# A change to a kernel

A Trainium2 kernel in Tile. Each change is traced through the code before it is run; then its result is given, and at the end why.

## The inputs

From the reference program:

~~~python
D_MODEL = 1024
BATCH = 1
SEQ = 4096
DEPTH = 2
DEC_BATCH = 1
DEC_SEQ = 32
PAST_LEN = 1024
CHUNK = 64
N_EVEN = (DEPTH + 1) // 2
N_ODD = DEPTH // 2
EPS = 1e-6
D_A = D_MODEL // 2
CONV_W = 31
CONV_PAD = CONV_W - 1
H_B = 4
DK_B = D_MODEL // 16
DV_B = D_MODEL // 8
D_BK = H_B * DK_B
D_BV = H_B * DV_B
GATE_RANK = 16
GATE_TAU = 16.0
GLA_CHUNK = CHUNK
D_C = D_MODEL
POOL_WINDOWS = (2, 4, 8, 16)
N_POOL_GROUPS = 4
POOL_GW = D_C // N_POOL_GROUPS
POOL_PAD = 15
EV_SPLITS = (D_A, 2 * D_A, 3 * D_A, 3 * D_A + D_BK, 3 * D_A + 2 * D_BK,
             3 * D_A + 2 * D_BK + D_BV, 3 * D_A + 2 * D_BK + 2 * D_BV)
EV_IN = 3 * D_A + 2 * D_BK + 2 * D_BV + GATE_RANK
kernel_name = "hybrid_conv_gla_pool_streaming_step"
_drawn_inputs = setup_inputs
def setup_inputs(seed: int = 0) -> dict:
    key = jax.random.key(seed)
    ks = jax.random.split(key, 25)
    def nrm(k, shape, s):
        return jax.random.normal(k, shape, jnp.float32) * s
    return {
        "x_prompt": nrm(ks[0], (BATCH, SEQ, D_MODEL), 1.0),
        "x_sample": nrm(ks[1], (DEC_BATCH, DEC_SEQ, D_MODEL), 1.0),
        "c_prompt": nrm(ks[2], (BATCH, D_MODEL), 1.0),
        "c_sample": nrm(ks[3], (DEC_BATCH, D_MODEL), 1.0),
        "state_conv": nrm(ks[4], (N_EVEN, DEC_BATCH, CONV_PAD, D_A), 0.5),
        "state_gla": nrm(ks[5], (N_EVEN, DEC_BATCH, H_B, DK_B, DV_B), 1.0),
        "state_pool": nrm(ks[6], (N_ODD, DEC_BATCH, POOL_PAD, D_C), 1.0),
        "norm_g": 1.0 + nrm(ks[7], (DEPTH, D_MODEL), 0.05),
        "ada_w": nrm(ks[8], (DEPTH, D_MODEL, 3 * D_MODEL), 0.5 * D_MODEL ** -0.5),
        "ada_b": nrm(ks[9], (DEPTH, 3 * D_MODEL), 0.02),
        "ev_w_in": nrm(ks[10], (N_EVEN, D_MODEL, EV_IN), D_MODEL ** -0.5),
        "ev_conv_w": nrm(ks[11], (N_EVEN, CONV_W, D_A), CONV_W ** -0.5),
        "ev_conv_b": nrm(ks[12], (N_EVEN, D_A), 0.02),
        "ev_ln_g": 1.0 + nrm(ks[13], (N_EVEN, D_A), 0.05),
        "ev_ln_b": nrm(ks[14], (N_EVEN, D_A), 0.02),
        "ev_gate_w2": nrm(ks[15], (N_EVEN, GATE_RANK, D_BK), GATE_RANK ** -0.5),
        "ev_gate_b": nrm(ks[16], (N_EVEN, D_BK), 0.1),
        "ev_head_g": 1.0 + nrm(ks[17], (N_EVEN, D_BV), 0.05),
        "ev_w_out": nrm(ks[18], (N_EVEN, D_A + D_BV, D_MODEL), (D_A + D_BV) ** -0.5),
        "od_w_in": nrm(ks[19], (N_ODD, D_MODEL, 2 * D_C), D_MODEL ** -0.5),
        "od_group_w": nrm(ks[20], (N_ODD, N_POOL_GROUPS, POOL_GW, POOL_GW), POOL_GW ** -0.5),
        "od_group_b": nrm(ks[21], (N_ODD, D_C), 0.02),
        "od_scale": 1.0 + nrm(ks[22], (N_ODD, D_C), 0.1),
        "od_w_out": nrm(ks[23], (N_ODD, D_C, D_MODEL), D_C ** -0.5),
        "final_g": 1.0 + nrm(ks[24], (D_MODEL,), 0.05),
    }
def setup_inputs(seed=0):
    import zlib
    import numpy as np
    out = dict(_drawn_inputs(seed))
    spreads = {}
    factors = {'state_pool': 2.959,
     'ev_conv_b': 8.0,
     'ev_ln_g': 8.0,
     'ev_ln_b': 49.28,
     'ev_head_g': 8.0,
     'od_group_b': 8.0,
     'od_scale': 2.885}
    for name, (base, spread) in spreads.items():
        noise = np.random.default_rng([zlib.crc32(name.encode()), seed]).standard_normal(out[name].shape)
        drawn = base * np.exp(spread * noise) if base else spread * noise
        out[name] = jnp.asarray(drawn.astype(out[name].dtype))
    for name, factor in factors.items():
        out[name] = (out[name] * factor).astype(out[name].dtype)
    return out
~~~

## The kernel

This version passes the check below. Parts that the changes do not touch are left out, as marked.

~~~python
from contextlib import ExitStack
import concourse.bass as bass
import concourse.tile as tile
from concourse import mybir
from concourse.masks import make_identity
from concourse._compat import with_exitstack
F32 = mybir.dt.float32
F32R = mybir.dt.float32r
BF16 = mybir.dt.bfloat16
U8 = mybir.dt.uint8
AF = mybir.ActivationFunctionType
ALU = mybir.AluOpType
PSUM = bass.MemoryType.PSUM
P = 128
D = 1024
KT = D // P
TB = 384
EPS = 1e-6
CW = 31
CP = CW - 1
PP = 15
WINS = (2, 4, 8, 16)
TAU = 1.0 / 16.0
SLOT = 2112
@with_exitstack
def trunk(
    ctx: ExitStack,
    tc: tile.TileContext,
    x_prompt, x_sample, c_prompt, c_sample, state_conv, state_gla, state_pool,
# ... lines 30 to 33 left out
):
    nc = tc.nc
    L = x_prompt.shape[1]
    NS = x_sample.shape[1]
    class Blk:
        pass
    blocks = []
# ... lines 41 to 50 left out
    for i, b in enumerate(blocks):
        b.i = i
        b.n = b.np + b.ns
        b.last = b.ns > 0
        b.subs = [(c, P, 0) for c in range(0, b.np, P)]
        if b.ns:
# ... lines 57 to 60 left out
    NB = len(blocks)
    LB = blocks[-1]
    assert LB.np % P == 0 and LB.np > 0 and L % P == 0
    def rows(ap_p, ap_s, blk, c0, n, seq):
        if seq:
            return ap_s[0, 0:n, :]
        return ap_p[0, blk.start + c0:blk.start + c0 + n, :]
    cst = ctx.enter_context(tc.tile_pool(name="cst", bufs=1))
    wp = ctx.enter_context(tc.tile_pool(name="wp", bufs=12))
    hp = ctx.enter_context(tc.tile_pool(name="hp", bufs=12))
    stg = ctx.enter_context(tc.tile_pool(name="stg", bufs=2))
    sm = ctx.enter_context(tc.tile_pool(name="sm", bufs=3))
    pp = ctx.enter_context(tc.tile_pool(name="pp", bufs=1, space=PSUM))
    turn = {"m": 0, "t": 0}
    def mm(shape, name):
        t = pp.tile(shape, F32, tag=f"m{turn['m']}", name=name, bufs=2)
        turn["m"] = (turn["m"] + 1) % 3
        return t
    def trt(shape, name):
        t = pp.tile(shape, F32, tag=f"t{turn['t']}", name=name, bufs=1)
        turn["t"] = (turn["t"] + 1) % 2
        return t
    def dr(shape, name):
        return tc.dram_tile(shape, F32, name=name)
    hfD = [dr([P, KT, b.n], f"hfD{b.i}") for b in blocks]
    gluD = [dr([P, 2, CP + b.n + (CP if b.last else 0)], f"gluD{b.i}") for b in blocks]
    cvD = [[dr([P, b.n], f"cvD{b.i}_{c}") for c in range(4)] for b in blocks]
    sgD = [dr([P, 4, b.n], f"sgD{b.i}") for b in blocks]
# ... lines 89 to 93 left out
    def split_w(w, st, nk, n):
        nc.scalar.activation(w[:, 0], st, AF.Copy)
        nc.vector.tensor_tensor(out=w[:, 1], in0=st, in1=w[:, 0].bitcast(F32), op=ALU.subtract)
    def wslot(name):
        return wp.tile([P, SLOT], F32R, tag="w", name=name)
    def load_wB(src, name, pool=None):
        st = stg.tile([P, KT, P], F32, tag="st", name=f"st_{name}")
        nc.sync.dma_start(st, src)
        t = wslot(f"w_{name}") if pool is None else pool.tile([P, 2 * KT * P], F32R, tag="wx", name=f"w_{name}", bufs=4)
        w = t[:, 0:2 * KT * P].rearrange("p (s k n) -> p s k n", s=2, k=KT)
        split_w(w, st, KT, P)
        return w
    def load_wA(src, name, n):
        st = stg.tile([P, 2, n], F32, tag="st", name=f"st_{name}")
        nc.sync.dma_start(st, src)
        t = wslot(f"w_{name}")
        w = t[:, 0:4 * n].rearrange("p (s k n) -> p s k n", s=2, k=2)
        split_w(w, st, 2, n)
        return w
    def split_h(src, n, name, hi_act, xpool=None):
        if xpool is None:
            h = hp.tile([P, 2, TB], F32R, tag="h", name=name)
        else:
            h = xpool[0].tile([P, 2, TB], F32R, tag="hx", name=name, bufs=xpool[1])
        if hi_act:
            nc.scalar.activation(h[:, 0, :n], src, AF.Copy)
        else:
            nc.vector.tensor_copy(h[:, 0, :n], src)
        nc.vector.tensor_tensor(out=h[:, 1, :n], in0=src, in1=h[:, 0, :n].bitcast(F32), op=ALU.subtract)
        return h
    PASS = ((0, 0), (0, 1), (1, 0))
    PIN = {"on": False}
    def mmul(*args, **kw):
        ins = nc.tensor.matmul(*args, **kw)
        if PIN["on"]:
            tc.keep_in_program_order(ins)
    def mtr(*args):
        ins = nc.tensor.transpose(*args)
        if PIN["on"]:
            tc.keep_in_program_order(ins)
    EARLY = (0, 1, 2, 3, 4, 5, 6, 7)
    LATE = (6, 7, 0, 1, 2, 3, 4, 5)
    def gemm_B(ps, w, h, n, ks=EARLY):
        m = 0
        for k in ks:
            for (wi, hi) in PASS:
                mmul(ps[:, :n], w[:, wi, k, :], h[k][:, hi, :n], start=(m == 0), stop=(m == 3 * KT - 1))
                m += 1
    def gemm_A(ps, h, c0, n, wf, cols, ks=EARLY):
        m = 0
        for k in ks:
            for (hi, wi) in PASS:
                mmul(ps[:n, :cols], h[k][:, hi, c0:c0 + n], wf(k, wi), start=(m == 0), stop=(m == 3 * KT - 1))
                m += 1
    def rstd_pool(out, ss, n, m, inv, name):
        t = sm.tile([P, m], F32, tag=f"rt{m}", name=f"rt_{name}")
        nc.gpsimd.tensor_scalar(out=t[:n], in0=ss, scalar1=inv, scalar2=EPS, op0=ALU.mult, op1=ALU.add)
        nc.gpsimd.tensor_tensor(out=out, in0=t[:n], in1=mhalf[:n, 0:m], op=ALU.pow)
    ident = cst.tile([P, P], F32, name="ident")
    make_identity(nc, ident)
    mhalf = cst.tile([P, 16], F32, name="mhalf")
    nc.gpsimd.memset(mhalf, -0.5)
    trif = hp.tile([P, P], F32, tag="h", name="trif")
# ... lines 157 to 159 left out
    tri = cst.tile([P, 2, P], U8, name="tri")
    for j in range(2):
        nc.vector.tensor_copy(tri[:, j, :], trif)
    scm = cst.tile([P, TB], F32, name="scm")
# ... lines 164 to 166 left out
    ones = cst.tile([P, 1], F32, name="ones")
    nc.gpsimd.memset(ones, 1.0)
    cinv = cst.tile([P, 16], F32, name="cinv")
    for t in range(16):
        nc.gpsimd.memset(cinv[:, t:t + 1], 1.0 / (t + 1))
    NR = 114
    R_C, R_AB, R_NG, R_CB, R_LG, R_LB, R_HG, R_GRB, R_SC, R_GB = 0, 16, 64, 80, 84, 88, 92, 96, 104, 112
    cv = cst.tile([P, P], F32, name="cv")
    cs = cst.tile([P, KT, 2], F32, name="cs")
    mod = [cst.tile([P, 2, 24], F32, name=f"mod{l}") for l in range(2)]
    gsc = [cst.tile([P, 2, 8], F32, name=f"gsc{l}") for l in range(2)]
    gbs = cst.tile([P, 8], F32, name="gbs")
    cwt = cst.tile([P, 4, CW], F32, name="cwt")
    stc = cst.tile([P, 4, CP], F32, name="stc")
    ust = cst.tile([P, 8, PP], F32, name="ust")
    gw2 = cst.tile([48, 256], F32R, name="gw2")
    rs1 = cst.tile([P, gt], F32, name="rs1")
    def ada_cols(l, c0, ps, nm):
        m0 = c0 // P
        nc.vector.tensor_tensor(
            out=mod[l][:, :, m0:m0 + nm].rearrange("p s m -> p m s"), in0=ps,
            in1=cv[:, R_AB + 24 * l + m0:R_AB + 24 * l + m0 + nm].unsqueeze(2).to_broadcast([P, nm, 2]),
            op=ALU.add)
    def ada_pe(l, c0, aw, pool):
        ps = trt([2, 256], f"ps_ar{l}_{c0}")
        for k in range(KT):
            nc.tensor.matmul(ps, cs[:, k, :], aw[:, k, :], start=(k == 0), stop=(k == KT - 1))
        r = pool.tile([2, 256], F32, tag="ar", name=f"ar{l}_{c0}", bufs=1)
        nc.scalar.activation(r, ps, AF.Copy)
        ps = trt([P, 2, 2], f"ps_ac{l}_{c0}")
        for m in range(2):
            nc.tensor.transpose(ps[:, m, :], r[:, m * P:(m + 1) * P], ident[:2, :2])
        ada_cols(l, c0, ps, 2)
    def ada_acc(acc, first, w, k):
        for s in range(2):
            if first:
                nc.vector.tensor_scalar(out=acc[:, s, :], in0=w, scalar1=cs[:, k, s:s + 1], scalar2=None, op0=ALU.mult)
            else:
                nc.vector.scalar_tensor_tensor(out=acc[:, s, :], in0=w, scalar=cs[:, k, s:s + 1], in1=acc[:, s, :],
                                               op0=ALU.mult, op1=ALU.add)
    def ada_sum(l, c0, acc, n, pool):
# ... lines 208 to 213 left out
        else:
            for s in range(2):
                br = pool.tile([1, n], F32, tag="br", name=f"br{l}_{c0}{s}", bufs=1)
# ... lines 217 to 222 left out
    def ada_dve(l, c0, aw, pool):
        acc = pool.tile([P, 2, 256], F32, tag="acc", name=f"acc{l}_{c0}", bufs=1)
        for k in range(KT):
            ada_acc(acc, k == 0, aw[:, k, :], k)
        list(ada_sum(l, c0, acc, 256, pool))
    def ada_back(l, c0, pool, gap=0):
        acc = pool.tile([P, 2, 512], F32, tag="acc", name=f"acc{l}_{c0}", bufs=1)
        for kp in range(4):
            st = stg.tile([P, 2, 512], F32, tag="st", name=f"aw{l}_{c0}{kp}")
            nc.sync.dma_start(st, ada_w[l].rearrange("(k p) n -> p k n", p=P)[:, 2 * kp:2 * kp + 2, c0:c0 + 512])
            for q in range(2):
                ada_acc(acc, kp == 0 and q == 0, st[:, q, :], 2 * kp + q)
            for _ in range(gap):
                yield
        yield from ada_sum(l, c0, acc, 512, pool)
        yield
    def ada_scale(l):
        nc.vector.scalar_tensor_tensor(
            out=gsc[l], in0=mod[l][:, :, 8:16], scalar=1.0,
            in1=cv[:, R_NG + 8 * l:R_NG + 8 * l + 8].unsqueeze(1).to_broadcast([P, 2, 8]),
            op0=ALU.add, op1=ALU.mult)
    def prepB(blk, xpool=None):
        hs = []
        for kp in range(4):
            hf = stg.tile([P, 2, TB], F32, tag="st", name=f"hfB{blk.i}_{kp}")
            nc.sync.dma_start(hf[:, :, :blk.n], hfD[blk.i][:, 2 * kp:2 * kp + 2, :])
            for q in range(2):
                hs.append(split_h(hf[:, q, :blk.n], blk.n, f"hB{blk.i}_{kp}{q}", True,
                                  (xpool, 2) if kp == 3 and xpool is not None else None))
        return hs
    odin = od_w_in[0].rearrange("(k p) n -> p k n", p=P)
    spT = cst.tile([P, 8, 16], F32, name="spT")
    folds = {}
    def fold_load(g):
        wv = wp.tile([P, KT, 256], F32, tag="w", name=f"wvf{g}")
        nc.sync.dma_start(wv, odin[:, :, g * 256:(g + 1) * 256])
        gw = hp.tile([P, 2, 256], F32, tag="h", name=f"gw{g}")
        nc.sync.dma_start(gw, od_group_w[0, g].rearrange("(k p) n -> p k n", p=P))
        folds[g] = wv, gw
    def fold(g):
        wv, gw = folds[g]
        wT = wp.tile([P, 2, D], F32, tag="w", name=f"wvT{g}")
# ... lines 265 to 271 left out
        wo = wp.tile([P, KT, 256], F32, tag="w", name=f"wvo{g}")
# ... lines 273 to 286 left out
        for m in range(2):
            j = 2 * g + m
            nc.vector.tensor_scalar(out=ust[:, j, :], in0=ps[:, m, 0:PP], scalar1=cv[:, R_SC + j:R_SC + j + 1],
                                    scalar2=None, op0=ALU.mult)
        yield
    win = ev_w_in[0].rearrange("(k p) n -> p k n", p=P)
    def load_x(blk, src, pool):
        xs = []
        for i, (c0, n, seq) in enumerate(blk.subs):
            xt = pool.tile([P, D], F32, tag="x", name=f"x_{blk.i}_{i}", bufs=3)
            nc.sync.dma_start(xt[:n], src(blk, i, c0, n, seq))
            xs.append(xt)
        return xs
    def modT(blk, xs, l, k, pool, tag, lname):
        ps = trt([P, TB], f"pst_{lname}{blk.i}_{k}")
        for (c0, n, seq), xt in zip(blk.subs, xs):
            nc.tensor.transpose(ps[:, c0:c0 + n], xt[:n, k * P:(k + 1) * P], ident[:n, :n])
        hf = pool.tile([P, TB], F32, tag=tag, name=f"hf_{lname}{blk.i}_{k}")
        for (c0, n, seq) in blk.segs:
            nc.scalar.activation(hf[:, c0:c0 + n], ps[:, c0:c0 + n], AF.Identity,
                                 scale=gsc[l][:, seq, k:k + 1], bias=mod[l][:, seq, k:k + 1])
        return hf
    def conv(items):
        for (out, src, c, w) in items:
            nc.vector.tensor_scalar(out=out[:, :w], in0=src[:, 0:w], scalar1=cwt[:, c, 0:1],
                                    scalar2=cv[:, R_CB + c:R_CB + c + 1], op0=ALU.mult, op1=ALU.add)
        for j in range(1, CW):
            for (out, src, c, w) in items:
                nc.vector.scalar_tensor_tensor(out=out[:, :w], in0=src[:, j:j + w], scalar=cwt[:, c, j:j + 1],
                                               in1=out[:, :w], op0=ALU.mult, op1=ALU.add)
    def conv_store(blk, co, c):
        nc.sync.dma_start(cvD[blk.i][c][:, 0:blk.np], co[:, 0:blk.np])
        if blk.last:
            nc.sync.dma_start(cvD[blk.i][c][:, blk.np:blk.n], co[:, blk.np + CP:blk.n + CP])
    GW = TB + CP
    a2ctx = ExitStack()
    a2 = a2ctx.enter_context(tc.tile_pool(name="A2", bufs=2, reuse_waits="tile", side="right"))
    with tc.tile_pool(name="A", bufs=2, reuse_waits="tile") as ap_:
        vc = hp.tile([P, P], F32, tag="h", name="vc")
        nc.sync.dma_start(vc[0:8, :], c_prompt[0].rearrange("(r p) -> r p", p=P))
        nc.sync.dma_start(vc[8:16, :], c_sample[0].rearrange("(r p) -> r p", p=P))
        vr = hp.tile([P, P], F32, tag="h", name="vr")
# ... lines 329 to 339 left out
        for i, c0 in enumerate((0, 1024, 256, 1280, 512, 1536, 768, 1792)):
            aw = wp.tile([P, KT, 256], F32, tag="w", name=f"aw0_{c0}")
# ... lines 342 to 345 left out
        spr = stg.tile([PP, D], F32, tag="st", name="spr")
# ... lines 347 to 352 left out
        def prep0_load(blk):
            xs = load_x(blk, xsrc0, ap_)
            for i, ((c0, n, seq), xt) in enumerate(zip(blk.subs, xs)):
                junk = ap_.tile([P, D], BF16, tag="junk", name=f"junk{blk.i}_{i}", bufs=1)
                ss = sm.tile([P, 1], F32, tag="ss", name=f"ss{blk.i}_{i}")
                nc.scalar.activation(junk[:n], xt[:n], AF.Square, accum_out=ss[:n])
                r = sm.tile([P, 1], F32, tag="r", name=f"r{blk.i}_{i}")
                rstd_pool(r[:n], ss[:n], n, 1, 1.0 / D, f"{blk.i}_{i}")
                nc.scalar.activation(xt[:n], xt[:n], AF.Copy, scale=r[:n])
            return xs
        def prep0(blk, xs, k):
            hf = modT(blk, xs, 0, k, ap_, "hf", "a")
            nc.sync.dma_start(hfD[blk.i][:, k, :], hf[:, :blk.n])
            return split_h(hf[:, :blk.n], blk.n, f"h0_{blk.i}_{k}", True, (ap_, 3) if k >= 6 else None)
        xs = prep0_load(blocks[0])
        for c0 in range(0, 1024, 256):
# ... lines 369 to 375 left out
        gwf = hp.tile([48, 256], F32, tag="h", name="gwf")
        for q in range(3):
            nc.sync.dma_start(gwf[16 * q:16 * q + 16, :], ev_gate_w2[0])
        gwh = hp.tile([48, 256], F32R, tag="h", name="gwh")
# ... lines 380 to 382 left out
        cw_r = hp.tile([CW, 512], F32, tag="h", name="cw_r")
        nc.sync.dma_start(cw_r, ev_conv_w[0])
        sc_r = hp.tile([CP, 512], F32, tag="h", name="sc_r")
# ... lines 386 to 403 left out
        def load_B(idx):
            e = bord[idx]
            if e[0] == "wv":
                kp = e[1]
                wBn[e[0], kp] = load_wv(kp)
            else:
                wBn[e[0], e[1]] = load_wB(win[:, :, e[2]:e[2] + P], f"{e[0]}{e[1]}")
        def load_wv(kp):
            st = stg.tile([P, 2, 528], F32, tag="st", name=f"st_wv{kp}")
            nc.sync.dma_start(st[:, :, 0:512], win[:, 2 * kp:2 * kp + 2, 2048:2560])
            nc.sync.dma_start(st[:, :, 512:528], win[:, 2 * kp:2 * kp + 2, 3072:3088])
            t = wslot(f"w_wv{kp}")
            w = t.rearrange("p (s k n) -> p s k n", s=2, k=2)
            split_w(w, st, 2, 528)
            return w
        back = [lambda c0=c0: list(ada_back(0, c0, ap_)) for c0 in (2048, 2560)]
        quota = -(-len(back) // (NB - 1))
        ghal = ap_.tile([P, 4, CP], F32, name="ghal", bufs=1)
# ... lines 422 to 425 left out
        for blk in blocks:
# ... lines 427 to 430 left out
            for idx, (kind, c, col) in enumerate(order):
                if blk.i == 0:
                    wA[kind, c] = load_wB(win[:, :, col:col + P], f"a{kind}{c}")
                if idx == 2 and blk.i + 1 < NB:
                    xs = prep0_load(blocks[blk.i + 1])
                if idx == 4 and blk.last:
                    hB = prepB(blocks[0])
                if 3 <= idx < 11 and blk.i + 1 < NB:
                    nxt.append(prep0(blocks[blk.i + 1], xs, idx - 3))
                ps = mm([P, TB], f"psA{blk.i}_{idx}")
                gemm_B(ps, wA[kind, c], hs, n, LATE if idx == len(order) - 1 else EARLY)
                if kind == "glu":
                    th = ap_.tile([P, TB], F32, tag="th", name=f"th{blk.i}_{c}")
                    nc.scalar.activation(th[:, :n], ps[:, :n], AF.Tanh, scale=0.5)
                    sig[c] = th
                elif kind == "val":
                    av = ap_.tile([P, TB], F32, tag="av", name=f"av{blk.i}_{c}")
                    nc.scalar.activation(av[:, :n], ps[:, :n], AF.Copy, scale=0.5)
                    g = a2.tile([P, GW], F32, tag="g", name=f"g{blk.i}_{c}", bufs=4)
# ... lines 450 to 454 left out
                    for (c0, m, seq) in blk.segs:
# ... lines 456 to 460 left out
                        off += m
                    if not blk.last:
                        nc.vector.tensor_copy(ghal[:, c, :], g[:, TB:TB + CP])
                    w = off - CP
# ... lines 465 to 468 left out
                    if blk.last:
                        for (a, dst) in ((blk.np, ncv_p), (off - CP, ncv_s)):
                            ps2 = trt([P, P], f"ps_ncv{c}_{a}")
                            nc.tensor.transpose(ps2[:CP, :], g[:, a:a + CP], ident)
                            o = ap_.tile([CP, P], F32, tag="ncv", name=f"ncv{c}_{a}")
                            nc.vector.tensor_copy(o, ps2[:CP, :])
                            nc.sync.dma_start(dst[0, 0, :, c * P:(c + 1) * P], o)
                else:
                    sgt = ap_.tile([P, TB], F32, tag="sgt", name=f"sgt{blk.i}_{c}")
                    nc.scalar.activation(sgt[:, :n], ps[:, :n], AF.Silu)
                    nc.sync.dma_start(sgD[blk.i][:, c, :], sgt[:, :n])
                if blk.last:
                    load_B(idx)
            for _ in range(quota):
# ... lines 483 to 485 left out
            for (g, c, w) in convs:
                items.append((a2.tile([P, TB], F32, tag="co", name=f"co{blk.i}_{c}"), g, c, w))
# ... lines 488 to 491 left out
    class PrepC:
        def __init__(self, blk, pool, xpool, tag):
            self.blk, self.pool, self.tag = blk, pool, tag
            n = blk.n
            self.cvt = pool.tile([P, 4, TB], F32, tag="cv", name=f"cvC{blk.i}", bufs=1)
            for c in range(4):
                nc.sync.dma_start(self.cvt[:, c, :n], cvD[blk.i][c])
            self.hs = [None] * 8
            self.xn = {}
            self.xpool = xpool
            if xpool is not None:
                self.ybt = xpool.tile([P, 2, TB], F32, tag="ybt", name=f"ybtC{blk.i}", bufs=1)
                nc.sync.dma_start(self.ybt[:, :, :n], ybD[blk.i][:, 2:4, :])
            self.yb((0, 1))
        def yb(self, heads):
            blk, n = self.blk, self.blk.n
            for h in heads:
                if h >= 2 and self.xpool is not None:
                    yb = self.ybt[:, h - 2, :]
                else:
                    yb = stg.tile([P, TB], F32, tag="st", name=f"ybC{blk.i}_{h}")
                    nc.sync.dma_start(yb[:, :n], ybD[blk.i][:, h, :])
                self.hs[4 + h] = split_h(yb[:, :n], n, f"hC{blk.i}_{4 + h}", True,
                                         (self.xpool, 2) if h >= 2 and self.xpool is not None else None)
        def ps(self, shape, name):
            return trt(shape, name) if self.tag is None else pp.tile(shape, F32, tag=self.tag, bufs=2, name=name)
        def ln(self, i):
            if i >= len(self.blk.subs):
                return
            c0, m, seq = self.blk.subs[i]
            nm = f"{self.blk.i}_{i}"
            ps = self.ps([P, 512], f"psln{nm}")
            for c in range(4):
                mtr(ps[:m, c * P:(c + 1) * P], self.cvt[:, c, c0:c0 + m], ident)
            st = sm.tile([P, 6], F32, tag="bns", name=f"bns{nm}")
            nc.vector.bn_stats(st[:m], ps[:m])
            mv = sm.tile([P, 2], F32, tag="bna", name=f"bna{nm}")
            nc.vector.bn_aggr(mv[:m], st[:m])
            r = sm.tile([P, 1], F32, tag="r", name=f"rC{nm}")
            rstd_pool(r[:m], mv[:m, 1:2], m, 1, 1.0, f"C{nm}")
            t = self.pool.tile([P, 512], F32, tag="xn", name=f"xn{nm}", bufs=3)
            nc.vector.tensor_scalar(out=t[:m], in0=ps[:m], scalar1=mv[:m, 0:1], scalar2=r[:m],
                                    op0=ALU.subtract, op1=ALU.mult)
            self.xn[i] = t
        def back(self, c):
            blk, n = self.blk, self.blk.n
            sgt = self.pool.tile([P, TB], F32, tag="sg", name=f"sgC{blk.i}_{c}", bufs=2)
            nc.sync.dma_start(sgt[:, :n], sgD[blk.i][:, c, :])
            ps = self.ps([P, TB], f"pslb{blk.i}_{c}")
            for i, (c0, m, seq) in enumerate(blk.subs):
                mtr(ps[:, c0:c0 + m], self.xn[i][:m, c * P:(c + 1) * P], ident[:m, :m])
            ya = self.pool.tile([P, TB], F32, tag="ya", name=f"ya{blk.i}_{c}", bufs=1)
            nc.scalar.activation(ya[:, :n], ps[:, :n], AF.Silu, scale=cv[:, R_LG + c:R_LG + c + 1],
                                 bias=cv[:, R_LB + c:R_LB + c + 1])
            nc.vector.tensor_tensor(out=ya[:, :n], in0=ya[:, :n], in1=sgt[:, :n], op=ALU.mult)
            self.hs[c] = split_h(ya[:, :n], n, f"hC{blk.i}_{c}", True)
    wout = ev_w_out[0].rearrange("(k p) n -> p k n", p=P)
    wC = {}
    def load_C(idx):
        nh, kp = idx // 4, idx % 4
        wC[nh, kp] = load_wA(wout[:, 2 * kp:2 * kp + 2, nh * 512:(nh + 1) * 512], f"c{nh}{kp}", 512)
    PIN["on"] = True
    with ExitStack() as bctx:
        bp = bctx.enter_context(tc.tile_pool(name="B", bufs=1, reuse_waits="tile"))
        a2ctx.close()
        b1ctx = ExitStack()
        b1 = b1ctx.enter_context(tc.tile_pool(name="B1", bufs=1, reuse_waits="tile"))
        b1.tile([P, 2, TB], F32R, tag="hx", name="hx_first", bufs=2)
        attm = []
        for r in range(4):
            t = bp.tile([P, 2, P], F32, name=f"attm{r}")
            nc.vector.memset(t, 0.0)
            attm.append(t)
        Sinit = bp.tile([P, 2, P], F32, tag="Sr", name="Sr_init", bufs=2)
        nc.vector.memset(Sinit, 0.0)
        exinit = bp.tile([P, 2, 4], F32, tag="ex2", name="ex2_init", bufs=2)
        nc.vector.memset(exinit, 1.0)
        G = {"S": Sinit, "ex2": exinit, "col": 3}
        class Rec:
            def __init__(self, blk, qt, kt, vt, g, fsc, ex2):
                self.blk, self.qt, self.kt, self.vt, self.g, self.fsc, self.ex2 = blk, qt, kt, vt, g, fsc, ex2
                self.St, self.po, self.on, self.kA, self.ku = {}, {}, {}, {}, {}
            def sub(self, i):
                c0, m, seq = self.blk.subs[i]
                return c0, m, seq, f"{self.blk.i}_{i}"
            def att(self, i):
                if i >= len(self.blk.subs):
                    return
                c0, m, seq, nm = self.sub(i)
                pa = [pp.tile([P, 2, P], F32, tag=("m1", "m1", "m2")[i], bufs=2, name=f"psat{nm}{par}") for par in range(2)]
                for j in range(2):
                    for par in range(2):
                        r0 = 64 * par
                        mmul(pa[par][:m, j, :m], self.kt[r0:r0 + 64, j, c0:c0 + m],
                             self.qt[r0:r0 + 64, j, c0:c0 + m], start=True, stop=True)
                for par in range(2):
                    nc.vector.copy_predicated(attm[2 * (i % 2) + par][:m, :, :m], tri[:m, :, :m], pa[par][:m, :, :m])
            def kT(self, i):
# ... lines 590 to 592 left out
                ku = pp.tile([P, 4, P], F32, tag="t1", name=f"psku{nm}")
                for j in range(2):
                    mtr(ku[:m, j, :], self.kt[:, j, c0:c0 + m], ident)
                kA = bp.tile([P, 2, P], F32, tag="kA", name=f"kA{nm}")
                nc.scalar.activation(kA[:m], ku[:m, 0:2, :], AF.Copy)
                self.kA[i], self.ku[i] = kA, ku
                if seq:
                    fin = bp.tile([P, 2, P], F32, tag="yb", name="fin_p")
# ... lines 601 to 603 left out
                    G["S"] = bp.tile([P, 2, P], F32, tag="Sr", name="Sr_s", bufs=2)
                    nc.sync.dma_start(G["S"], state_gla[0, 0].rearrange("(j r) d v -> (r d) j v", j=2))
                St = bp.tile([P, 2, P], F32, tag="St", name=f"St{nm}", bufs=2)
                for j in range(2):
                    nc.vector.tensor_scalar(out=St[:, j, :], in0=G["S"][:, j, :], scalar1=self.fsc[:, j, i:i + 1],
                                            scalar2=None, op0=ALU.mult)
                self.St[i] = St
            def upd(self, i):
# ... lines 612 to 620 left out
                             start=True, stop=True)
                G["S"] = bp.tile([P, 2, P], F32, tag="Sr", name=f"Sr{nm}", bufs=2)
                nc.vector.tensor_tensor(out=G["S"], in0=pu, in1=self.St[i], op=ALU.add)
                if seq:
                    fin = bp.tile([P, 2, P], F32, tag="yb", name="fin_s")
                    nc.vector.tensor_tensor(out=fin, in0=G["S"], in1=self.ex2[:, :, i + 1:i + 2].to_broadcast([P, 2, P]),
                                            op=ALU.mult)
                    nc.sync.dma_start(ngl_s[0, 0].rearrange("(j r) d v -> (r d) j v", j=2), fin)
            def out(self, i):
                if i >= len(self.blk.subs):
                    return
                c0, m, seq, nm = self.sub(i)
                po = [pp.tile([P, 2, P], F32, tag=("m2", "m1", "m2")[i], bufs=2, name=f"pso{nm}{par}") for par in range(2)]
                for j in range(2):
                    for par in range(2):
                        hd = 2 * j + par
                        mmul(po[par][:m, j, :], attm[2 * (i % 2) + par][:m, j, :m], self.vt[i][:m, hd * P:(hd + 1) * P],
                             start=True, stop=False)
                    for par in range(2):
                        r0 = 64 * par
                        mmul(po[par][:m, j, :], self.qt[r0:r0 + 64, j, c0:c0 + m], self.St[i][r0:r0 + 64, j, :],
                             start=False, stop=True)
                ss4 = sm.tile([P, 2, 2], F32, tag="ss4", name=f"ss4{nm}")
                junk = bp.tile([P, P], BF16, tag="junkB", name=f"junkB{nm}")
                for par in range(2):
                    for j in range(2):
                        nc.scalar.activation(junk[:m], po[par][:m, j, :], AF.Square, accum_out=ss4[:m, par, j:j + 1])
                r4 = sm.tile([P, 2, 2], F32, tag="r4", name=f"r4{nm}")
                rstd_pool(r4[:m].rearrange("p a b -> p (a b)"), ss4[:m].rearrange("p a b -> p (a b)"), m, 4, 1.0 / P,
                          f"B{nm}")
                on = bp.tile([P, 512], F32, tag="on", name=f"on{nm}")
                onv = on.rearrange("p (j r v) -> p j r v", j=2, r=2)
                for par in range(2):
                    nc.vector.tensor_tensor(out=onv[:m, :, par, :], in0=po[par][:m],
                                            in1=r4[:m, par, :].unsqueeze(2).to_broadcast([m, 2, P]), op=ALU.mult)
                self.on[i] = on
            def turn(self, i):
                if i >= len(self.blk.subs):
                    return
                c0, m, seq, nm = self.sub(i)
                ps = pp.tile([P, 4, P], F32, tag="t0", name=f"psoT{nm}")
                for h in range(4):
                    mtr(ps[:, h, :m], self.on[i][:m, h * P:(h + 1) * P], ident[:m, :m])
                yb = bp.tile([P, 4, P], F32, tag="yb", name=f"yb{nm}")
                nc.vector.tensor_tensor(out=yb[:, :, :m], in0=ps[:, :, :m], in1=self.g[:, :, c0:c0 + m], op=ALU.mult)
                nc.sync.dma_start(ybD[self.blk.i][:, :, c0:c0 + m], yb[:, :, :m])
        def v_unit(blk, hs, vt, lrt, i, half):
            if i >= len(blk.subs):
                return
            c0, m, seq = blk.subs[i]
            ps = pp.tile([P, 264], F32, tag="m0", bufs=2, name=f"psv{blk.i}_{i}{half}")
            q = 0
            for k in range(KT):
                for (hi, wi) in PASS:
                    mmul(ps[:m, :], hs[k][:, hi, c0:c0 + m],
                         wBn["wv", k // 2][:, wi, k % 2, half * 264:(half + 1) * 264],
                         start=(q == 0), stop=(q == 3 * KT - 1))
                    q += 1
            if half == 0:
                nc.scalar.activation(vt[i][:m, 0:264], ps[:m, :], AF.Copy)
            else:
                nc.scalar.activation(lrt[:m, i, :], ps[:m, 248:264], AF.Copy)
                nc.scalar.activation(vt[i][:m, 264:512], ps[:m, 0:248], AF.Copy)
        def conv_B(blk):
            items = []
            for c in (2, 3):
                gl = bp.tile([P, GW], F32, tag=f"gl{c}", name=f"glB{blk.i}_{c}")
                w = blk.n + (CP if blk.last else 0)
                nc.sync.dma_start(gl[:, :w + CP], gluD[blk.i][:, c - 2, :])
                items.append((bp.tile([P, TB], F32, tag=f"co{c}", name=f"coB{blk.i}_{c}"), gl, c, w))
            conv(items)
            for (co, gl, c, w) in items:
                conv_store(blk, co, c)
        prev = None
        nop = lambda *a: None
        hs = hB
        for blk in blocks:
            pa, pk, pu, po, pt = (prev.att, prev.kT, prev.upd, prev.out, prev.turn) if prev else (nop,) * 5
            n = blk.n
            nsub = len(blk.subs)
            def two(t):
                return t[:, 0:2 * n].rearrange("p (j n) -> p j n", j=2)
            vt = [bp.tile([P, 512], F32, tag="vt", name=f"vt{blk.i}_{i}", bufs=4) for i in range(nsub)]
            lrt = bp.tile([P, 3, 16], F32, tag="lrt", name=f"lrt{blk.i}")
            pa(0), pk(0)
            v_unit(blk, hs, vt, lrt, 0, 0)
            pu(0), pa(1)
            v_unit(blk, hs, vt, lrt, 0, 1)
            pk(1), po(0)
            v_unit(blk, hs, vt, lrt, 1, 0)
            pu(1), po(1)
            v_unit(blk, hs, vt, lrt, 1, 1)
            pk(2), pa(2)
            v_unit(blk, hs, vt, lrt, 2, 0)
            pu(2), pt(0)
            v_unit(blk, hs, vt, lrt, 2, 1)
            po(2), pt(1)
            lrs = b1.tile([P, 2 * TB], F32R, tag="az", name=f"lrs{blk.i}")[:, 0:144].rearrange("p (i a b) -> p i a b", i=3, a=3)
            for (i0, i1, m) in ([(0, nsub, P)] if not blk.last else [(i, i + 1, sb[1]) for i, sb in enumerate(blk.subs)]):
                nc.vector.tensor_copy(lrs[:m, i0:i1, 0::2, :],
                                      lrt[:m, i0:i1, :].unsqueeze(2).to_broadcast([m, i1 - i0, 2, 16]))
                nc.vector.tensor_tensor(out=lrs[:m, i0:i1, 1, :], in0=lrt[:m, i0:i1, :],
                                        in1=lrs[:m, i0:i1, 0, :].bitcast(F32), op=ALU.subtract)
            ps = pp.tile([P, TB], F32, tag="m0", bufs=2, name=f"pslr{blk.i}")
            for i, (c0, m, seq) in enumerate(blk.subs):
                mtr(ps[:48, c0:c0 + m], lrs[:m, i].rearrange("p a b -> p (a b)").bitcast(F32), ident[:m, :m])
            lrT = b1.tile([48, TB], F32R, tag="be", name=f"lrT{blk.i}")
            nc.scalar.activation(lrT[:, :n], ps[:48, :n], AF.Copy)
            g = bp.tile([P, 4, TB], F32, tag="bg", name=f"bg{blk.i}")
            def gate_unit(h, ks=EARLY):
                e = b1.tile([P, TB], F32, tag="be", name=f"be{blk.i}_{h}")
                ps = pp.tile([P, TB], F32, tag="m0", bufs=2, name=f"psg{blk.i}_{h}")
                gemm_B(ps, wBn["bg", h], hs, n, ks)
                nc.scalar.activation(e[:, :n], ps[:, :n], AF.Exp, scale=-1.0)
                nc.scalar.activation(g[:, h, :n], ps[:, :n], AF.Copy, scale=cv[:, R_HG + h:R_HG + h + 1])
                nc.scalar.activation(e[:, :n], e[:, :n], AF.Ln, bias=1.0)
                nc.scalar.activation(e[:, :n], e[:, :n], AF.Exp, scale=-1.0)
                nc.vector.tensor_tensor(out=g[:, h, :n], in0=g[:, h, :n], in1=e[:, :n], op=ALU.mult)
            azt = b1.tile([P, 2 * TB], F32, tag="az", name=f"az{blk.i}")
            mzt = b1.tile([P, 2 * TB], F32, tag="mz", name=f"mz{blk.i}")
            Bt = b1.tile([P, 2 * TB], F32, tag="Bt", name=f"Bt{blk.i}")
            if blk.i == 0:
                pre = tc.keep_in_program_order(nc.scalar.preload_act_table_set("natural_log_exp_and_others"))
                with tc.issue_after(pre.ins):
                    gate_unit(0)
            else:
                gate_unit(0)
            for j in range(2):
                ps = pp.tile([P, TB], F32, tag="m1", bufs=2, name=f"psz{blk.i}_{j}")
                mmul(ps[:, :n], gw2[:, j * P:(j + 1) * P], lrT[:, :n], start=True, stop=True)
                gb = cv[:, R_GB + j:R_GB + j + 1]
                nc.scalar.activation(two(azt)[:, j, :], ps[:, :n], AF.Abs, bias=gb)
                mz_ins = nc.vector.tensor_scalar(out=two(mzt)[:, j, :], in0=ps[:, :n], scalar1=gb, scalar2=0.0,
                                                 op0=ALU.add, op1=ALU.min)
            pt(2)
            af, mf = azt[:, 0:2 * n], mzt[:, 0:2 * n]
            nc.scalar.activation(af, af, AF.Exp, scale=-1.0)
            nc.scalar.activation(af, af, AF.Ln, bias=1.0)
            nc.vector.tensor_tensor(out=mf, in0=mf, in1=af, op=ALU.subtract)
            for j in range(2):
                nc.vector.tensor_tensor_scan(out=two(Bt)[:, j, :], data0=scm[:, :n], data1=two(mzt)[:, j, :],
                                             initial=0.0, op0=ALU.mult, op1=ALU.add)
            ex1 = bp.tile([P, 2, 3], F32, tag="ex1", name=f"ex1{blk.i}")
            ex2 = bp.tile([P, 2, 4], F32, tag="ex2", name=f"ex2{blk.i}", bufs=2)
            nc.vector.tensor_copy(ex2[:, :, 0:1], G["ex2"][:, :, G["col"]:G["col"] + 1])
            Bc = mzt
            for i, (c0, m, seq) in enumerate(blk.subs):
                mid = c0 + m // 2 - 1
                la = two(Bt)[:, :, mid:mid + 1]
                nc.vector.tensor_tensor(out=two(Bc)[:, :, c0:c0 + m], in0=two(Bt)[:, :, c0:c0 + m],
                                        in1=la.to_broadcast([P, 2, m]), op=ALU.subtract)
                nc.scalar.activation(ex1[:, :, i:i + 1], la, AF.Exp, scale=TAU)
                nc.scalar.activation(ex2[:, :, i + 1:i + 2], two(Bc)[:, :, c0 + m - 1:c0 + m], AF.Exp, scale=TAU)
            fsc = bp.tile([P, 2, 3], F32, tag="fsc", name=f"fsc{blk.i}", bufs=2)
            npsub = blk.np // P
            nc.vector.tensor_tensor(out=fsc[:, :, 0:npsub], in0=ex1[:, :, 0:npsub], in1=ex2[:, :, 0:npsub], op=ALU.mult)
            if blk.last:
                nc.vector.tensor_copy(fsc[:, :, npsub:npsub + 1], ex1[:, :, npsub:npsub + 1])
            G["ex2"], G["col"] = ex2, nsub
            Eq = bp.tile([P, 2 * TB], F32, tag="Eq", name=f"Eq{blk.i}")
            Ek = bp.tile([P, 2 * TB], F32, tag="Ek", name=f"Ek{blk.i}")
            nc.scalar.activation(Ek[:, 0:2 * n], Bc[:, 0:2 * n], AF.Exp, scale=-TAU)
            nc.scalar.activation(Eq[:, 0:2 * n], Bc[:, 0:2 * n], AF.Exp, scale=TAU)
            gate_unit(1)
            gate_unit(2)
            nxt = None
            if blk.i + 1 < NB:
                nxt = prepB(blocks[blk.i + 1], None if blocks[blk.i + 1].last else b1)
            qt, kt = two(Eq), two(Ek)
            for j in range(2):
                ps = pp.tile([P, TB], F32, tag="m0", bufs=2, name=f"psk{blk.i}_{j}")
                gemm_B(ps, wBn["k", j], hs, n)
                nc.vector.tensor_tensor(out=kt[:, j, :], in0=ps[:, :n], in1=kt[:, j, :], op=ALU.mult)
            for j in range(2):
                ps = pp.tile([P, TB], F32, tag="m0", bufs=2, name=f"psq{blk.i}_{j}")
                gemm_B(ps, wBn["q", j], hs, n)
                nc.vector.scalar_tensor_tensor(out=qt[:, j, :], in0=ps[:, :n], scalar=0.125, in1=qt[:, j, :],
                                               op0=ALU.mult, op1=ALU.mult)
            gate_unit(3, LATE)
            if prev:
                with tc.issue_after(prev.mark):
                    conv_B(prev.blk)
            prev = Rec(blk, qt, kt, vt, g, fsc, ex2)
            prev.mark = mz_ins.ins
            if blk.last:
                for idx in range(8):
                    load_C(idx)
            hs = nxt
        b1ctx.close()
        cectx = ExitStack()
        ce = cectx.enter_context(tc.tile_pool(name="CE", bufs=1, reuse_waits="tile", side="right"))
        ce.tile([P, 512], F32, tag="xn", name="xn_first", bufs=3)
        nxtC = PrepC(blocks[0], ce, None, "m0")
        nxtC.yb((2, 3))
        pa, pk, pu, po, pt = prev.att, prev.kT, prev.upd, prev.out, prev.turn
        pa(0), pk(0), nxtC.ln(0), pu(0), pa(1), nxtC.ln(1), pk(1), po(0), nxtC.ln(2), pu(1), po(1)
        nxtC.back(0), pk(2), pa(2), nxtC.back(1), pu(2), pt(0), po(2), pt(1), nxtC.back(2), nxtC.back(3), pt(2)
        with tc.issue_after(prev.mark):
            conv_B(prev.blk)
    wD = {}
    dord = []
    for j in range(8):
        dord += [("u", j), ("g", j)]
    def load_D(idx, pool=None):
        kind, j = dord[idx]
        if kind == "u":
            src = wvD[j // 2][:, :, (j % 2) * P:(j % 2 + 1) * P]
        else:
            src = odin[:, :, D + j * P:D + (j + 1) * P]
        wD[kind, j] = load_wB(src, f"d{kind}{j}", pool)
    xp = ctx.enter_context(tc.tile_pool(name="xp", bufs=3, reuse_waits="tile"))
    xsrc1 = lambda blk, i, c0, n, seq: x1D[blk.i][i]
    halo = cst.tile([P, 8, PP], F32, name="halo")
    nc.vector.memset(halo, 0.0)
    def prepD_load(blk):
        xs = load_x(blk, xsrc1, xp)
        for i, ((c0, n, seq), xt) in enumerate(zip(blk.subs, xs)):
            nc.scalar.activation(xt[:n], xt[:n], AF.Copy, scale=rs1[:n, blk.gt + i:blk.gt + i + 1])
        return xs
    def prepD(blk, xs, k):
        hf = modT(blk, xs, 1, k, stg, "st", "d")
        return split_h(hf[:, :blk.n], blk.n, f"h1_{blk.i}_{k}", True)
    with tc.tile_pool(name="C", bufs=2, reuse_waits="tile") as cp:
        grow = cp.tile([P, 2, D], F32, name="grow0", bufs=1)
        for s in range(2):
            nc.sync.dma_start(grow[:, s, :], gateD[0][s, :].partition_broadcast(P))
        def back_ada():
            for c0 in range(0, 3072, 512):
                yield from ada_back(1, c0, cp, 2 if NB > 8 else 0)
            ada_scale(1)
        def back_fold():
            for g in (2, 3):
                fold_load(g)
                yield
                yield
                yield
                yield from fold(g)
        bgs = [back_ada(), back_fold()]
        per_unit = 1 if NB > 8 else 8
        for blk in blocks:
            xs = load_x(blk, xsrc0, xp)
            cur = nxtC
            nxtC = PrepC(blocks[blk.i + 1], ce, cp, None) if not blk.last else None
            units = [(i, nh) for i in range(len(blk.subs)) for nh in range(2)]
            for u, (i, nh) in enumerate(units):
                c0, m, seq = blk.subs[i]
                xt = xs[i]
                ps = mm([P, 512], f"psC{blk.i}_{i}{nh}")
                gemm_A(ps, cur.hs, c0, m, lambda k, wi: wC[nh, k // 2][:, wi, k % 2, :], 512,
                       LATE if u == len(units) - 1 else EARLY)
                cols = slice(nh * 512, (nh + 1) * 512)
                t = cp.tile([P, 512], F32, tag="pg", name=f"pgC{blk.i}_{i}{nh}")
                nc.vector.tensor_tensor(out=t[:m], in0=ps[:m], in1=grow[:m, seq, cols], op=ALU.mult)
                nc.vector.tensor_tensor(out=xt[:m, cols], in0=t[:m], in1=xt[:m, cols], op=ALU.add)
                if nh == 1:
                    nc.sync.dma_start(x1D[blk.i][i], xt[:m])
                    junk = cp.tile([P, 512], F32, tag="pg", name=f"junkC{blk.i}_{i}").bitcast(BF16)
                    ss = sm.tile([P, 1], F32, tag="ss", name=f"ssC{blk.i}_{i}")
                    nc.scalar.activation(junk[:m], xt[:m], AF.Square, accum_out=ss[:m])
                    rstd_pool(rs1[:m, blk.gt + i:blk.gt + i + 1], ss[:m], m, 1, 1.0 / D, f"C1{blk.i}_{i}")
                if nxtC:
                    if u == len(units) - 1:
                        nxtC.yb((2, 3))
                    if u < 3:
                        nxtC.ln(u)
                    if u == 3:
                        nxtC.back(0), nxtC.back(1)
                    if u == 4:
                        nxtC.back(2), nxtC.back(3)
                    if len(units) == 4 and u == 3:
                        nxtC.back(2), nxtC.back(3)
                for _ in range(per_unit if blk.i else 0):
                    for bg in bgs:
                        next(bg, None)
            if blk.i == NB - 2:
                for bg in bgs:
                    for _ in bg:
                        pass
                for idx in range(4):
                    load_D(idx)
        PIN["on"] = False
        for idx in range(4, 12):
            load_D(idx)
        xsD = prepD_load(blocks[0])
        hsD = [prepD(blocks[0], xsD, k) for k in range(KT)]
    cectx.close()
    wE = {}
    wout1 = od_w_out[0].rearrange("(k p) n -> p k n", p=P)
    def load_E(idx):
        nh, kp = idx // 4, idx % 4
        wE[nh, kp] = load_wA(wout1[:, 2 * kp:2 * kp + 2, nh * 512:(nh + 1) * 512], f"e{nh}{kp}", 512)
    MR = PP + NS
    wR = {}
    def rv_load(nh, kp):
        wR[nh, kp] = load_wA(odin[:, 2 * kp:2 * kp + 2, nh * 512:(nh + 1) * 512], f"r{nh}{kp}", 512)
    def rv_gemm(nh, hs):
        ps = mm([P, 512], f"psrv{nh}")
        gemm_A(ps, hs, LB.np - PP, MR, lambda k, wi: wR[nh, k // 2][:, wi, k % 2, :], 512)
        o = xp.tile([MR, 512], F32, tag="x", name=f"rvo{nh}")
        nc.scalar.activation(o, ps[:MR, :], AF.Copy)
        nc.sync.dma_start(npl_p[0, 0, :, nh * 512:(nh + 1) * 512], o[0:PP, :])
        nc.sync.dma_start(npl_s[0, 0, :, nh * 512:(nh + 1) * 512], o[MR - PP:MR, :])
    UW = TB + PP
    with tc.tile_pool(name="D", bufs=2, reuse_waits="tile") as dp:
# ... lines 925 to 927 left out
        for blk in blocks:
            n = blk.n
            nxt = []
            w = n + (PP if blk.last else 0)
            for idx, (kind, j) in enumerate(dord):
                if idx == 2 and blk.i + 1 < NB:
                    xs = prepD_load(blocks[blk.i + 1])
                if 6 <= idx < 14 and blk.i + 1 < NB:
                    nxt.append(prepD(blocks[blk.i + 1], xs, idx - 6))
                ps = mm([P, TB], f"psD{blk.i}_{idx}")
                gemm_B(ps, wD[kind, j], hs, n)
                if kind == "u":
                    wn = WINS[j // 2]
                    u = dp.tile([P, UW], F32, tag="u", name=f"u{blk.i}_{j}")
                    nc.vector.tensor_copy(u[:, 0:PP], halo[:, j, :])
                    off = PP
                    for (c0, m, seq) in blk.segs:
# ... lines 945 to 949 left out
                        off += m
                    if not blk.last:
                        nc.vector.tensor_copy(halo[:, j, :], u[:, TB:TB + PP])
                    s, lo, step = u, 0, 1
                    while step < wn:
                        t = dp.tile([P, UW], F32, tag="s", name=f"s{blk.i}_{j}_{step}")
# ... lines 956 to 959 left out
                    pt = dp.tile([P, UW], F32, tag="p", name=f"p{blk.i}_{j}", bufs=1)
# ... lines 961 to 966 left out
                else:
                    sgt = dp.tile([P, TB], F32, tag="sg", name=f"sgD{blk.i}_{j}")
# ... lines 969 to 974 left out
                    nc.sync.dma_start(y1D[blk.i][:, j, :], y1[:, :n])
                if blk.last:
                    if 2 <= idx < 6:
                        rv_load(0, idx - 2)
# ... lines 979 to 987 left out
    with tc.tile_pool(name="E", bufs=2, reuse_waits="tile") as ep:
        grow = ep.tile([P, 2, D], F32, name="grow1", bufs=1)
        for s in range(2):
            nc.sync.dma_start(grow[:, s, :], gateD[1][s, :].partition_broadcast(P))
        fg = ep.tile([P, D], F32, name="fg", bufs=1)
        nc.sync.dma_start(fg, final_g.partition_broadcast(P))
        def prepE(blk):
            hs = []
            for kp in range(4):
                t = stg.tile([P, 2, TB], F32, tag="st", name=f"y1E{blk.i}_{kp}")
                nc.sync.dma_start(t[:, :, :blk.n], y1D[blk.i][:, 2 * kp:2 * kp + 2, :])
                for q in range(2):
                    hs.append(split_h(t[:, q, :blk.n], blk.n, f"hE{blk.i}_{kp}{q}", True))
            return hs
        hs = prepE(blocks[0])
        for blk in blocks:
            xs = load_x(blk, xsrc1, xp)
            nxt = None
            if blk.i + 1 < NB:
                nxt = prepE(blocks[blk.i + 1])
            for i, (c0, m, seq) in enumerate(blk.subs):
                xt = xs[i]
                for nh in range(2):
# ... lines 1011 to 1013 left out
                    t = ep.tile([P, 512], F32, tag="pg", name=f"pgE{blk.i}_{i}{nh}")
                    nc.vector.tensor_tensor(out=t[:m], in0=ps[:m], in1=grow[:m, seq, cols], op=ALU.mult)
                    nc.vector.tensor_tensor(out=xt[:m, cols], in0=t[:m], in1=xt[:m, cols], op=ALU.add)
                junk = ep.tile([P, D], BF16, tag="junk", name=f"junkE{blk.i}_{i}", bufs=1)
                ss = sm.tile([P, 1], F32, tag="ss", name=f"ssE{blk.i}_{i}")
                nc.scalar.activation(junk[:m], xt[:m], AF.Square, accum_out=ss[:m])
                r = sm.tile([P, 1], F32, tag="r", name=f"rE{blk.i}_{i}")
# ... lines 1021 to 1024 left out
_INS = ["x_prompt", "x_sample", "c_prompt", "c_sample", "state_conv", "state_gla", "state_pool",
# ... lines 1026 to 1028 left out
def outs_of(inputs):
    xp, xs = inputs["x_prompt"].shape, inputs["x_sample"].shape
    sc, sg, sp = inputs["state_conv"].shape, inputs["state_gla"].shape, inputs["state_pool"].shape
    return [xp, xs, sc, sg, sp, sc, sg, sp]
def kernel(**inputs):
# ... lines 1034 to 1038 left out
    for name in _INS:
        a = np.ascontiguousarray(inputs[name])
        arrays[f"in_{name}"] = a
        args.append(nc.dram_tensor(f"in_{name}", a.shape, mybir.dt.from_np(a.dtype), kind="ExternalInput").ap())
    shapes = outs_of(inputs)
    for i, shape in enumerate(shapes):
        args.append(nc.dram_tensor(f"out_{i}", shape, F32, kind="ExternalOutput").ap())
# ... lines 1046 to 1050 left out
~~~

## The check

Each version is built for the chip and then run in the instruction-level simulator with its race detector on. The run must end, and the outputs must be finite and agree with the reference within bounds. A version can fail by a data race, a semaphore race, a deadlock, NaN or inf, wrong values, a read of memory that it has not written, or a refusal by the build. The simulator fills memory that was never written with NaN and refuses most reads of bytes that still belong to an earlier tile. Tile gives a tile its slot at its first write; tiles of one tag take their slots in the order in which the code first writes them, while other ready work may be reordered; a deadlock over slots is found when the kernel is built.

## Change 1, to the kernel above

~~~diff
--- before.py
+++ after.py
@@ -724,11 +724,11 @@
             ps = pp.tile([P, TB], F32, tag="m0", bufs=2, name=f"pslr{blk.i}")
             for i, (c0, m, seq) in enumerate(blk.subs):
                 mtr(ps[:48, c0:c0 + m], lrs[:m, i].rearrange("p a b -> p (a b)").bitcast(F32), ident[:m, :m])
-            lrT = b1.tile([48, TB], F32R, tag="be", name=f"lrT{blk.i}")
+            lrT = bp.tile([48, TB], F32R, tag="be", name=f"lrT{blk.i}")
             nc.scalar.activation(lrT[:, :n], ps[:48, :n], AF.Copy)
             g = bp.tile([P, 4, TB], F32, tag="bg", name=f"bg{blk.i}")
             def gate_unit(h, ks=EARLY):
-                e = b1.tile([P, TB], F32, tag="be", name=f"be{blk.i}_{h}")
+                e = bp.tile([P, TB], F32, tag="be", name=f"be{blk.i}_{h}")
                 ps = pp.tile([P, TB], F32, tag="m0", bufs=2, name=f"psg{blk.i}_{h}")
                 gemm_B(ps, wBn["bg", h], hs, n, ks)
                 nc.scalar.activation(e[:, :n], ps[:, :n], AF.Exp, scale=-1.0)
@@ -796,6 +796,11 @@
                 gemm_B(ps, wBn["q", j], hs, n)
                 nc.vector.scalar_tensor_tensor(out=qt[:, j, :], in0=ps[:, :n], scalar=0.125, in1=qt[:, j, :],
                                                op0=ALU.mult, op1=ALU.mult)
+            if blk.last:
+                b1ctx.close()
+                cectx = ExitStack()
+                ce = cectx.enter_context(tc.tile_pool(name="CE", bufs=1, reuse_waits="tile", side="right"))
+                nxtC = PrepC(blocks[0], ce, None, "m0")
             gate_unit(3, LATE)
             if prev:
                 with tc.issue_after(prev.mark):
@@ -806,11 +811,6 @@
                 for idx in range(8):
                     load_C(idx)
             hs = nxt
-        b1ctx.close()
-        cectx = ExitStack()
-        ce = cectx.enter_context(tc.tile_pool(name="CE", bufs=1, reuse_waits="tile", side="right"))
-        ce.tile([P, 512], F32, tag="xn", name="xn_first", bufs=3)
-        nxtC = PrepC(blocks[0], ce, None, "m0")
         nxtC.yb((2, 3))
         pa, pk, pu, po, pt = prev.att, prev.kT, prev.upd, prev.out, prev.turn
         pa(0), pk(0), nxtC.ln(0), pu(0), pa(1), nxtC.ln(1), pk(1), po(0), nxtC.ln(2), pu(1), po(1)
~~~

### Trace

1. The diff, in order.
- `lrT` moves from `b1` to `bp`, tag "be", [48, 384] F32R, 1536 bytes a partition.
- `e` in `gate_unit` moves from `b1` to `bp`, same tag, one slot.
- In the last trip, before `gate_unit(3, LATE)`, the new block closes `b1`, opens CE on the right side and builds `PrepC(blocks[0], ce, None, "m0")`.
- The same lines after the loop go, and with them the unwritten `xn_first` tile.

2. Trip counts. L = 4096 and TB = 384 fit ten blocks of 384 and a last one of np = 256, ns = 32, so NB = 11 and n = 288, with subs 128, 128, 32. The elided block construction is not shown in full; this split satisfies its assert.

3. Does anything of `b1` live past the early close? Its tags are "hx", "az", "mz", "Bt" and formerly "be". `Bc = mzt` is last read by the `Ek` and `Eq` exponentials, before the close. `azt` and `Bt` finish earlier. `hs` of the last block comes from `prepB(..., None if blocks[...].last else b1)`, so all eight tiles are in `hp`. `gate_unit(3, LATE)` now writes `e` in `bp`. No later line names `b1`; this closes.

4. Tag "be" in `bp`, trip 0: `lrT` is written by ACT, then `e` for head 0 wants the slot, while the two `psz` matmuls that read `lrT` come later in the text. PIN holds PE order: gate 0's GEMM, then `psz`. `gate_unit(0)` finishes its GEMM into one "m0" bank; its first Exp waits for `lrT` to be released by `psz`, which goes to "m1" and needs nothing from `e`. PE thus reaches `psz`. But could ACT hold the Exp in front of what `psz` needs? `psz` needs `lrT` only, already written. The "m1" banks free through `azt`'s Abs and `mzt`; there are two banks and two j values, so both matmuls run before any Abs of this trip. The one-slot sequence is the same as it had in `b1`; only the pool differs. The trips in the middle and at the end keep this order.

5. Data for the early PrepC. It reads `cvD[0][c]` and `ybD[0]` heads 0 and 1. For c = 2, 3 the writer is `conv_B(prev.blk)` of trip 1. For `ybD[0]` it is `turn(0)`, `turn(1)`, `turn(2)`, called in trip 1. The reader is in trip 10. Tile's recorded dependency orders DRAM tile writes before these DMAs. The sources exist under those names.

6. Slots for the early PrepC. `yb((0, 1))` takes two "st" and two "h" tiles. "h" holds the last block's eight `hs`, so 10 of 12 are in use; the trip-9 tiles were released by trip 9's GEMMs. "st" has two slots, and both of `yb`'s are consumed by `split_h` without needing PE. `load_C` takes its "st" and "w" slots afterwards; the w slots are released by GEMMs already issued in the pinned order. No wait points forward to gate 3.

7. Operands: `e` and `lrT` stay ACT outputs in SBUF, with the same shape and dtype. The PSUM tags do not change: PrepC's constructor uses no bank.

8. Space. `bp` grows by 1536 bytes and lives together with CE. CE is "cv" 6144, "xn" 3 x 2048 = 6144, "sg" 3072, "ya" 1536, in all 16896. The old B1 was "hx" 6144, "az", "mz", "Bt" 3072 each, "be" 1536, also 16896. So the old peak with B1 and the old peak with CE were equal. B + B1 keeps its sum, but B + CE rises by 1536. Dropping `xn_first` saves nothing, since `ln` requests "xn" with bufs=3. A byte sum is needed.

9. Permanent pools, padded to 32 bytes:
- `wp`: 12 x 8448 = 101376.
- `hp`: 12 x 3072 = 36864.
- `stg`: 2 x 4224 = 8448.
- `sm`: eight tags ("rt1", "ss", "r", "rt4", "ss4", "r4", "bns", "bna") x 96 = 768.
- `cst`: ident 512, mhalf 64, tri 256, scm 1536, ones 32, cinv 64, cv 512, cs 64, mod 384, gsc 128, gbs 32, cwt 512, stc 480, ust 480, gw2 1024, rs1 (33 columns) 160, spT 512, halo 480; sum 7232.
Total 154688. Elided lines could only add to this.

10. `bp` before the change: attm 4096, Sr 2048, ex2 64, kA 1024, yb 2048, St 2048, junkB 256, on 2048, gl2 and gl3 2 x 1664 = 3328, co2 and co3 3072, vt 8192, lrt 192, bg 6144, ex1 32, fsc 64, Eq 3072, Ek 3072. Sum 40800. Part of `upd` is left out and is not guessed at.

11. Limit: the Trainium skill's SBUF page gives 224 KiB active less 16 KiB of descriptor scratch, about 208 KiB usable, 212992 bytes. Before: 154688 + 40800 + 16896 = 212384, which leaves 608. After: 154688 + 42336 + 16896 = 213920, over by 928. Is `halo`, requested only later, the difference? Without its 480 bytes the sum is 213440, still over by 448.

12. Is the limit plausible against the other phases? Phase C: 154688 + CE 16896 + xp 12288 + C (grow 8192, pg 4096, acc 4096, br 2048, hx 6144, ybt 3072 = 27648) = 211520, which fits under 212992. Phase A with A2 comes to about 208900 from printed tags. All phases fit, with the old B phase the tightest; nothing contradicts 212992. The lines where `nc` is built are left out, so a different scratch reserve cannot be excluded.

13. Could closing B1 first make room? CE sits at the right end, from about 208 KiB less 16896, about 196,000. B sits on the left and stays open until its `with` ends, reaching 154688 + 42336 = 197024. B1's freed bytes lie above B, inside this count already. B and CE overlap by 928 bytes, and both are live for `cvt` against B's tiles.

14. Weighing. Lifetimes, sources, slots and PE order close in steps 3 to 6. The one fault found is the space of B plus CE, met when pools are laid out, on every schedule. The forecast is a refusal by the build for lack of SBUF; the residual doubt is the exact usable limit and the elided lines.

Verdict before the run: the build refuses it (chance of passing: 24 in 100).

### Result

The version was refused by the build.

~~~text
ValueError: Not enough space for pool "CE" with 16.5 kb per partition, max_allocated=0 in MemoryType.SB. There was 15.4375 kb per partition left
  Pool allocated at kernel.py:802
  line 1047, in kernel: trunk(tc, *args)
~~~

## Trying a fix

Steps 8 to 13 of the trace found this: pool "CE" asks 16.5 kb, 16896 bytes, and finds 15.4375 kb, 15808, so 1088 are missing, against 928 counted. The "be" slot moved into `bp` costs 1536; only the last `gate_unit(3, LATE)` needs a slot outside `b1`.

~~~diff
--- before.py
+++ after.py
@@ -725,9 +725,9 @@
             for i, (c0, m, seq) in enumerate(blk.subs):
                 mtr(ps[:48, c0:c0 + m], lrs[:m, i].rearrange("p a b -> p (a b)").bitcast(F32), ident[:m, :m])
-            lrT = bp.tile([48, TB], F32R, tag="be", name=f"lrT{blk.i}")
+            lrT = b1.tile([48, TB], F32R, tag="be", name=f"lrT{blk.i}")
             nc.scalar.activation(lrT[:, :n], ps[:48, :n], AF.Copy)
             g = bp.tile([P, 4, TB], F32, tag="bg", name=f"bg{blk.i}")
-            def gate_unit(h, ks=EARLY):
-                e = bp.tile([P, TB], F32, tag="be", name=f"be{blk.i}_{h}")
+            def gate_unit(h, ks=EARLY, pool=b1, tag="be"):
+                e = pool.tile([P, TB], F32, tag=tag, name=f"be{blk.i}_{h}", bufs=1)
                 ps = pp.tile([P, TB], F32, tag="m0", bufs=2, name=f"psg{blk.i}_{h}")
                 gemm_B(ps, wBn["bg", h], hs, n, ks)
@@ -802,5 +802,8 @@
                 ce = cectx.enter_context(tc.tile_pool(name="CE", bufs=1, reuse_waits="tile", side="right"))
                 nxtC = PrepC(blocks[0], ce, None, "m0")
-            gate_unit(3, LATE)
+            if blk.last:
+                gate_unit(3, LATE, ce, "ya")
+            else:
+                gate_unit(3, LATE)
             if prev:
                 with tc.issue_after(prev.mark):
~~~

B shrinks by 1536 bytes, so 17344 should be left for CE's 16896, 448 spare. The last gate's `e` borrows the "ya" slot of the same 1536 bytes, adding none, and its final reader, the multiply into `g`, waits for nothing of `back(0)`, which writes "ya" later. B1 is closed only after its last use. The remaining risk is a wait or race in the earlier PrepC that the space refusal hid; the slot and order counts speak against it. Chance of passing: 85 in 100.

The patched version passed the check.

The pass bears out the space cure: with `lrT` and the ordinary `e` back in `b1` and the last `e` in CE's existing "ya" slot, the pools fit. The early `PrepC` ran without a race or deadlock, though not on a chip. The patch cures the fault. It gives up only the move of "be" into `bp`, and the first "ya" write must wait for that `e`'s last reader. The 17344 bytes are calculated; the run prints none.

## Why change 1 failed

The rule, taken from the message, is that a pool must fit in the SBUF bytes left when it is opened. Closing B1 gives back nothing of B, which stays open until its `with` ends. In the passing kernel "be" stood in `b1` and was freed before CE opened; that protected the same CE pool.

On a chip. The build refuses this version, so no program exists and nothing reaches a chip.

The trace in hindsight. The forecast was right, and steps 8 to 13 decided it. The byte margins are off by 160: step 11's "over by 928" and step 13's "overlap by 928 bytes" should be 1088, step 11's "leaves 608" should be 448, and its "still over by 448" without `halo` should be 608. The printed tiles do sum as the trace says, so the missing bytes lie outside that count, perhaps in left-out lines, as step 9 allowed, or in the exact usable limit; the message does not tell these apart. Step 4's "both matmuls run before any Abs of this trip" is not forced: the code orders each Abs only after its own matmul. Step 12's doubt about the reserve is settled for the verdict, since the build did run out. The early close and the early PrepC of steps 3, 5 and 6 ran clean in the patched version, with the last `e` in `ce` instead of `bp`. Step 4's "be" slot in `bp` was never run.

To carry over. When a tile moves from a pool that closes early to one that stays open, add the padded bytes by which that pool grows to the sum for every pool open beside it; a tile that shares a slot already large enough adds none. Where the slack is a few hundred bytes, one [P, 384] fp32 slot can decide it.
